# A change to a kernel

A Trainium2 kernel in raw Bass. Each change is traced through the code before it is run; then its result is given, and at the end why.

## The inputs

From the reference program:

~~~python
D_MODEL = 1024
BATCH = 1
SEQ = 2048
DEPTH = 1
CHUNK = 64
Q_BLOCK = 128
MLA_HEADS = 8
MLA_NOPE = 64
MLA_ROPE = 32
MLA_V = 64
MLA_Q_RANK = 256
MLA_KV_RANK = 128
ROPE_THETA = 10000.0
D_MLA = MLA_HEADS * MLA_V
HG_HEADS = 4
HG_DK = 128
HG_DV = 128
D_HG = HG_HEADS * HG_DV
D_MIX = D_MLA + D_HG
IN_SIZES = (MLA_Q_RANK, MLA_KV_RANK, MLA_ROPE, HG_HEADS * HG_DK, HG_HEADS * HG_DV, HG_HEADS * HG_DK, HG_HEADS * HG_DV)
IN_COLS = sum(IN_SIZES)
N_GROUPS = 4
EXPERTS_PER_GROUP = 8
N_EXPERTS = N_GROUPS * EXPERTS_PER_GROUP
TOP_K = 2
D_EXPERT = 512
MOE_BLOCK = 128
RMS_EPS = 1e-6
LN_EPS = 1e-5
ALPHA = (2.0 * DEPTH) ** 0.25
BETA = (8.0 * DEPTH) ** -0.25
kernel_name = "hybrid_mla_hgrn2_hiermoe_deepnorm"
~~~

The reference program's inputs, by name, type and shape:

~~~text
x: float32 [1, 2048, 1024]
positions: int32 [1, 2048]
w_in: float32 [1, 1024, 2464]
q_norm_g: float32 [1, 256]
w_uq: float32 [1, 256, 768]
kv_norm_g: float32 [1, 128]
w_ukv: float32 [1, 128, 1024]
mla_out_g: float32 [1, 512]
hg_lb_logits: float32 [2, 512]
hg_norm_g: float32 [1, 128]
w_out: float32 [1, 1024, 1024]
ln1_g: float32 [1, 1024]
ln1_b: float32 [1, 1024]
w_router_group: float32 [1, 1024, 4]
b_router_group: float32 [1, 4]
w_router_expert: float32 [1, 1024, 32]
b_router_expert: float32 [1, 32]
w1: float32 [1, 32, 1024, 512]
w3: float32 [1, 32, 1024, 512]
w2: float32 [1, 32, 512, 1024]
ln2_g: float32 [1, 1024]
ln2_b: float32 [1, 1024]
~~~

## The kernel

This version passes the check below. Parts that the changes do not touch are left out, as marked.

~~~python
from contextlib import ExitStack
import numpy as np
import concourse.bass as bass
from concourse import mybir
F32 = mybir.dt.float32
I32 = mybir.dt.int32
U32 = mybir.dt.uint32
F32R = mybir.dt.float32r
ALU = mybir.AluOpType
ACT = mybir.ActivationFunctionType
AX = mybir.AxisListType.X
P = 128
SEQ, DM = 2048, 1024
KT = DM // P
Q_RANK, KV_RANK, ROPE = 256, 128, 32
NOPE, VD, HEADS = 64, 64, 8
# ... lines 17 to 31 left out
C = 32
# ... lines 33 to 46 left out
        self.op, self.cell, self.sem = op, cell, sem
# ... lines 48 to 57 left out
def shape_constants():
    c = {}
    c["ident"] = np.eye(P, dtype=np.float32)
    s = np.arange(P)
    c["causal"] = ((s[:, None] <= s[None, :]) & (s[:, None] // C == s[None, :] // C)).astype(np.float32)
    c["before"] = (s[:, None] < s[None, :]).astype(np.float32)
    col = np.zeros((P, 8), np.float32)
    freq = (np.float32(10000.0) ** (-(np.arange(0, ROPE, 2, dtype=np.float32) / np.float32(ROPE)))).astype(np.float32)
    j = s % 64
    col[:, C_INVF] = freq[j % 16]
    col[:, C_TURN] = np.where(j < 32, 0.25, 0.0)
    col[:, C_RAD] = np.where(j < 32, np.pi / 2, 0.0)
    col[:, C_SIGN] = np.where((j >= 32) & (j < 48), -1.0, 1.0)
    col[:, C_REPS] = RMS_EPS
    col[:, C_LEPS] = LN_EPS
    col[:, C_PAD] = SEQ + 1 + s
# ... lines 74 to 82 stand in the diff
    row[:, R_GROUP:R_GROUP + NE] = np.arange(NE) // EPG
    row[:, R_BLOCK:R_BLOCK + P] = np.arange(P)
    c["rows"] = row
    c["token"] = (np.arange(NT)[None, :] * P + s[:, None]).astype(np.float32)
    c["restart"] = np.tile((np.arange(HG * SPAN) % C != 0).astype(np.float32), (P, 1))
    return c
def lay_out(inputs):
    a = {n: np.asarray(v) for n, v in inputs.items()}
    cols = np.concatenate([np.arange(416), np.arange(400, 416), np.arange(384, 400), np.arange(416, 2464)])
    column = lambda v: np.ascontiguousarray(v.reshape(-1, P).T)
    a["w_in"] = np.ascontiguousarray(a["w_in"][0][:, cols])
    for n in ("q_norm_g", "kv_norm_g", "hg_norm_g"):
        a[n] = column(a[n][0])
    a["mla_out_g"] = column(a["mla_out_g"][0])
# ... lines 97 to 103 stand in the diff
    a["hg_lb_logits"] = np.ascontiguousarray(a["hg_lb_logits"].reshape(2, HG, P).transpose(2, 0, 1))
    return a
def phase_0(nc, t, d):
    with ExitStack() as ctx:
        sb = lambda name, shape, dt=F32: ctx.enter_context(nc.sbuf_tensor(name, shape, dt))
        sem = lambda name: ctx.enter_context(nc.semaphore(name))
        pos_i = sb("pos_i", [P, SEQ], I32)
        ang = sb("ang", [P, SEQ])
        turns = sb("turns", [P, SEQ])
# ... lines 113 to 116 left out
        loaded = sem("const_loaded")
        steps = sem("dve0_steps")
        act_steps = sem("act0_steps")
        with nc.Block() as block:
            @block.sync
# ... lines 122 to 128 stand in the diff
                ):
                    sp.dma_start(dst, src).then_inc(loaded, 16)
                sp.dma_start(t["xt"][:], d["x"][0].rearrange("(s i p) n -> s p i n", p=P, i=2)[0]).then_inc(t["x_loaded"], 16)
# ... lines 132 to 138 stand in the diff
                nc.scalar.activation(lbe[:], lbl[:], ACT.Exp).then_inc(act_steps, 1)
                act.wait_ge(steps, 15)
                nc.scalar.activation(t["trig"][:], ang[:], ACT.Sin).then_inc(act_steps, 1)
            @block.vector
            def _(v):
                n = [0]
                def step(ins, after=True):
# ... lines 146 to 152 stand in the diff
                step(v.tensor_tensor(lbm[:], lbl[:, 0, :], lbl[:, 1, :], ALU.max))
                step(v.tensor_tensor(lbl[:, 0, :], lbl[:, 0, :], lbm[:], ALU.subtract))
                step(v.tensor_tensor(lbl[:, 1, :], lbl[:, 1, :], lbm[:], ALU.subtract))
                col = lambda c: t["cols"][:, c:c + 1]
                step(v.tensor_scalar(ang[:], ang[:], col(C_INVF), None, ALU.mult))
                step(v.tensor_scalar(turns[:], ang[:], 1.0 / (2 * np.pi), col(C_TURN), ALU.mult, ALU.add))
# ... lines 159 to 171 left out
                step(v.tensor_scalar(t["trig"][:], t["trig"][:], col(C_SIGN), None, ALU.mult))
def phase_a(nc, t, d):
    with ExitStack() as ctx:
        sb = lambda name, shape, dt=F32: ctx.enter_context(nc.sbuf_tensor(name, shape, dt))
        sems = []
        def sem(name):
            sems.append(nc.alloc_semaphore(name))
            return sems[-1]
        psum = lambda name: ctx.enter_context(nc.psum_tensor(name, [P, 512], F32))
# ... lines 181 to 213 left out
        k_turned = sem("k_turned"); kt_ready = sem("kt_ready"); a_done = sem("a_done"); a_ready = sem("a_ready")
# ... lines 215 to 219 left out
        with nc.Block() as block:
            @block.sync
            def _(sp):
                def span(m, last):
                    if not last:
                        sp.wait_ge(x_turned, m * 4 + 4)
                        sp.dma_start(xt[:], xd[m + 1]).then_inc(x_loaded, 16)
                    sp.wait_ge(r_steps, m * 3 + 3)
                    sp.dma_start(rT[:, :, bass.ds(m * SPAN, SPAN)], ot[:]).then_inc(stored, 16)
                span(0, False)
                with sp.Fori(1, NS - 1) as m:
                    span(m, False)
                span(NS - 1, True)
                sp.wait_ge(stored, 16 * NS)
            @block.tensor
            def _(pe):
# ... lines 236 to 264 left out
                def span(m, last):
# ... lines 266 to 331 left out
                    if not last:
                        pe.wait_ge(a_ready, m * 2 + 2)
# ... lines 334 to 336 left out
                    def update(c):
# ... lines 338 to 340 left out
                        for h in range(HG):
                            ins = pe.matmul(UB[c % 2][:, h * P:(h + 1) * P], kt[j * C:(j + 1) * C, i, h, :],
                                            vt[j * C:(j + 1) * C, i, h * P:(h + 1) * P], start=True, stop=True,
                                            tile_position=(j * C, 0))
# ... lines 345 to 355 left out
                    for c in range(NC):
                        i, j = divmod(c, P // C)
                        if j == 0:
                            pe.wait_ge(a_ready, m * 2 + 1 + i)
# ... lines 360 to 378 left out
            def _(act):
                def xT_part(m):
                    for n in range(0, 4, 2):
                        act.wait_ge(x_turned, m * 4 + 1 + n)
                        nc.scalar.copy(xT[:, 2 * n:2 * n + 2, :], B[(2 + n) % 4][:].rearrange("p (k n) -> p k n", k=2)).then_inc(xT_act, 1)
                xT_part(0)
                def span(m, last):
# ... lines 386 to 415 left out
                    for n, (p, b) in enumerate(((15, 2), (17, 0), (18, 1))):
                        act.wait_ge(projected, m * 18 + p)
                        nc.scalar.copy(cqr[:, n, :], B[b][:, 0:SPAN]).then_inc(c_raw, 1)
# ... lines 419 to 427 left out
                    for i in range(2):
                        act.wait_ge(k_turned, m * 2 + 1 + i)
                        nc.scalar.copy(kt[:, i], B[i][:].rearrange("p (h n) -> p h n", h=HG)).then_inc(kt_ready, 1)
                    since(act, stored, m * 16)
                    act.wait_ge(scaled, m * 3 + 3)
                    for i in range(2):
                        act.wait_ge(inter_done, m * NC + (i + 1) * NC // 2)
                        o = OB[i][:].rearrange("p (h n) -> p h n", h=HG)
                        nc.scalar.copy(ot[:, :, i * P:(i + 1) * P], o).then_inc(o_ready, 1)
# ... lines 437 to 446 left out
            def _(pool):
                nc.gpsimd.memset(state[:, 1], 0.0).then_inc(init, 1)
                nc.gpsimd.memset(lmx[:, :, NC:NC + 1], 0.0).then_inc(init, 1)
            @block.vector
            def _(v):
# ... lines 452 to 457 left out
                def span(m, last):
# ... lines 459 to 497 left out
                    v.tensor_tensor(t["krp"][0:64, bass.ds(m * SPAN, SPAN)], B[3][0:64, 0:SPAN],
                                    t["trig"][0:64, bass.ds(m * SPAN, SPAN)], ALU.mult).then_inc(kr_ready, 1)
# ... lines 500 to 502 left out
                    for i in range(2):
                        v.wait_ge(a_done, m * 2 + 1 + i)
                        v.scalar_tensor_tensor(am[:, i], B[2 + i][:].rearrange("p (h n) -> p h n", h=HG), 3.0e38,
                                               t["causal"][:].unsqueeze(1).broadcast_to([P, HG, P]),
                                               ALU.min, ALU.mult).then_inc(a_ready, 1)
# ... lines 508 to 522 left out
                    v.scalar_tensor_tensor(t["ckvn"][:, bass.ds(m * SPAN, SPAN)], cqr[:, 0, :], t["gkv"][:, 0:1],
# ... lines 524 to 539 left out
HEAD_STEPS = [list(range(NQ)) if h % 2 == 0 else list(range(NQ))[::-1] for h in range(HEADS)]
STEPS_B = [(h, q) for h in range(HEADS) for q in HEAD_STEPS[h]]
NI = len(STEPS_B)
PIECES = [[(2 * q + i) // 4 + 1 for i in range(2)] for _, q in STEPS_B]
EXP_AT = [[sum(map(sum, PIECES[:n])) + i * PIECES[n][0] for i in range(2)] for n in range(NI)]
# ... lines 545 to 560 stand in the diff
    if q > 3 or h + 1 == HEADS:
        return []
    pieces = prep_of(h + 1)
# ... lines 564 to 567 left out
def slots_in(n, i):
    if n == 0:
        return range(0)
    if n > NI:
        return range(NU, SLOTS) if i == 0 else range(0)
# ... lines 573 to 575 left out
def bank_order():
    order = [("prep", p) for p in prep_of(0)]
    for n in range(NI):
        for i in range(2):
            order += [("score", (n, i, j)) for j in range(PIECES[n][i])] + [("prep", p) for p in prep_in(n, i)]
# ... lines 581 to 588 stand in the diff
        sb = lambda name, shape, dt=F32: ctx.enter_context(nc.sbuf_tensor(name, shape, dt))
# ... lines 590 to 599 stand in the diff
        oT = sb("oT", [P, 2, 2 * P])
        a = sb("a_out", [P, 4, 2, VD])
        mx = sb("mx", [P, 4, 4])
        mxa = sb("mxa", [P, 2 * NI])
        nmx = sb("nmx", [P, 2 * NI])
        rsum = sb("rsum", [P, 2 * NI, 4])
# ... lines 606 to 613 stand in the diff
        o_copied = sem("o_copied"); o_folded = sem("o_folded"); cleared = sem("cleared"); rs_ready = sem("rs_ready"); rin_ready = sem("rin_ready")
        a_ready = sem("out_ready"); a_stored = [sem(f"out_stored{i}") for i in range(4)]
        wq_d = d["w_uq"].rearrange("g (k p) x c -> g p k x c", p=P)
        wkv_d = d["w_ukv"]
# ... lines 618 to 620 left out
        def width(n, i, j):
            return min(512, (2 * STEPS_B[n][1] + i + 1) * P - j * 512)
        def pair_halves(n, g):
            return ((0, 0), (0, 1), (1, 1)) if g == STEPS_B[n][1] else ((0, 0), (0, 1), (1, 0), (1, 1))
        with nc.Block() as block:
            @block.sync
            def _(sp):
                def weights(g):
                    if g > 1:
# ... lines 630 to 636 stand in the diff
                for name, src in (("ga", d["mla_out_g"]), ("wr", d["w_router"].rearrange("(k p) n -> p k n", p=P)),
                                  ("rb", d["b_router"].broadcast_to([P, NG + NE]))):
                    sp.dma_start(t[name][:], src).then_inc(t["c_loaded"], 16)
                for n, (h, q) in enumerate(STEPS_B):
                    if n % (2 * NQ) == NQ - 1 and 1 < h // 2 + 1 < HEADS // 2:
                        weights(h // 2 + 1)
                    sp.wait_ge(a_ready, n + 1)
                    sp.dma_start(ad[q, :, :, h * VD:(h + 1) * VD], a[:, n % 4]).then_inc(a_stored[n % 4], 16)
                for i in range(4):
                    sp.wait_ge(a_stored[i], 16 * NI // 4)
# ... lines 647 to 654 stand in the diff
                        pe.wait_ge(rope_copied, 2 * e + 2)
                        return S[e]
                    kind, who = S_ORDER[e - 4]
                    if kind == "score":
                        n, i, j = who
                        pe.wait_ge(exp_done, EXP_AT[n][i] + j + 1)
                    elif who[0] == "q":
# ... lines 662 to 668 stand in the diff
                def project(p):
                    kind, h, c = p
                    x, g = h % 2, h // 2 % 2
                    at = slice(c * 512, (c + 1) * 512)
                    if c == 0 and x == 0 and kind == "k":
# ... lines 674 to 680 stand in the diff
                    else:
                        for i in range(4):
                            ins = pe.matmul(b[:, i * P:(i + 1) * P], t["ckvn"][:, (4 * c + i) * P:(4 * c + i + 1) * P],
                                            wv[:, g], start=True, stop=True)
                    ins.then_inc(prep, 1)
                def score(n, i):
# ... lines 687 to 711 stand in the diff
                    ins.then_inc(turned, 1)
# ... lines 713 to 722 stand in the diff
                        pe.wait_ge(v_lo, V_AT[at + 1])
                    pe.wait_ge(t_hi, u + 1)
                    pe.wait_ge(t_lo, u + 1)
                    for m, (kk, w) in enumerate(((0, ph), (1, ph), (1, pl), (0, pl))):
                        narrow = kk == 1 and g == q
                        o = out[:, P:2 * P] if narrow else out
                        at = slice(2 * P, 3 * P) if narrow else slice(kk * 2 * P, (kk + 1) * 2 * P)
                        ins = pe.matmul(o, v[:, 2 * g + kk], w[:, u % RING, at], start=(g == 0 and m == 0), stop=(g == q and m == 3))
# ... lines 731 to 739 stand in the diff
                for n in range(NI + 2):
                    for i in range(2):
# ... lines 742 to 745 left out
                        for s in slots_in(n, i):
                            if s < NU:
                                turn(s)
                            if LAG <= s < NU + LAG:
                                weigh(s - LAG)
                            if s in FOLD_SLOT:
                                fold(FOLD_SLOT[s])
            @block.scalar
            def _(act):
# ... lines 755 to 770 stand in the diff
                                           b[:].rearrange("p (i x c) -> p x i c", i=4, x=2)[:, x]).then_inc(v_hi, 1)
                def exp(n, i, j):
# ... lines 773 to 779 left out
                    nc.scalar.activation(probs(n, i)[:, j * 512:j * 512 + w], S[S_AT["score", (n, i, j)] % 4][:, 0:w], ACT.Exp, scale=SCALE,
                                         bias=nmx[:, tile:tile + 1], accum_out=rsum[:, tile, j:j + 1]).then_inc(exp_done, 1)
                def cast(u):
                    act.wait_ge(turned, u + 1)
# ... lines 784 to 795 stand in the diff
                    for i in range(2):
                        slots = slots_in(n, i)
                        pieces = PIECES[n][i] if n < NI else 0
                        for k in range(max(len(slots), pieces)):
                            if k < len(slots):
                                if slots[k] < NU:
                                    cast(slots[k])
                                if slots[k] in COPY_SLOT:
                                    copy_o(COPY_SLOT[slots[k]])
                            if k < pieces:
                                exp(n, i, k)
# ... lines 807 to 812 stand in the diff
                def rope(p):
# ... lines 814 to 820 stand in the diff
                    v.wait_ge(v_hi, V_AT[PREP_NO[p] + 1])
                    for x in range(2):
                        rows = vs[:, (h + x) % 3, 4 * c:4 * c + 4]
                        v.tensor_tensor(rows[:, :, VD:2 * VD], b[:].rearrange("p (i x c) -> p x i c", i=4, x=2)[:, x],
                                        rows[:, :, 0:VD].bitcast(F32), ALU.subtract).then_inc(v_lo, 1)
# ... lines 826 to 830 left out
                def peak(n, i):
                    tile, pieces, part = 2 * n + i, PIECES[n][i], EXP_AT[n][i]
                    for j in range(pieces):
                        b, w = S[S_AT["score", (n, i, j)] % 4], width(n, i, j)
                        v.wait_ge(scored, part + j + 1)
# ... lines 836 to 841 left out
                    v.wait_ge(mx_all, tile + 1)
                    v.tensor_scalar(nmx[:, tile:tile + 1], mxa[:, tile:tile + 1], -SCALE, None, ALU.mult).then_inc(nmx_ready, 1)
# ... lines 844 to 863 stand in the diff
                for n in range(NI + 2):
                    for i in range(2):
                        if n < NI:
                            peak(n, i)
                            for p in prep_in(n, i):
                                ready(p)
# ... lines 870 to 875 stand in the diff
    with ExitStack() as ctx:
        sb = lambda name, shape, dt=F32: ctx.enter_context(nc.sbuf_tensor(name, shape, dt))
        sem = lambda name: ctx.enter_context(nc.semaphore(name))
        psum = lambda name, n=512: ctx.enter_context(nc.psum_tensor(name, [P, n], F32))
# ... lines 880 to 897 left out
        A = [psum(f"cA{i}") for i in range(1)]
        M = [psum(f"cM{i}") for i in range(4)]
        H = [psum(f"cH{i}") for i in range(2)]
# ... lines 901 to 913 left out
        w_loaded = [sem(f"wo_loaded{i}") for i in range(4)]
# ... lines 915 to 921 left out
        with nc.Block() as block:
            @block.sync
            def _(sp):
                sp.dma_start(rts[:], rT[:, :, 0:2 * P]).then_inc(r_loaded, 16)
                sp.dma_start(ap[:], ad[0]).then_inc(a_loaded, 16)
                w = d["w_out"][0].rearrange("(k p) n -> p k n", p=P)
                for n, k in enumerate(W_ORDER):
                    if n >= 4:
                        sp.wait_ge(wl_ready, n - 3)
                    sp.dma_start(words(n), w[:, k]).then_inc(w_loaded[n % 4], 16)
                sp.dma_start(xs[:], xd[0]).then_inc(x_loaded, 16)
                sp.dma_start(g1[:], d["ln1_g"].broadcast_to([P, DM])).then_inc(g_loaded, 16)
                sp.dma_start(b1[:], d["ln1_b"].broadcast_to([P, DM])).then_inc(g_loaded, 16)
                def step(m, last):
                    if not last:
                        sp.wait_ge(a_norm, m * 2 + 2)
                        sp.dma_start(ap[:], ad[m + 1]).then_inc(a_loaded, 16)
                    for i in range(2):
                        if i == 1 and not last:
                            sp.wait_ge(rl_ready, m * 2 + 2)
                            sp.dma_start(rts[:], rT[:, :, bass.ds((m + 1) * 2 * P, 2 * P)]).then_inc(r_loaded, 16)
                            sp.wait_ge(res, m * 4 + 4)
                            sp.dma_start(xs[:], xd[m + 1]).then_inc(x_loaded, 16)
                        sp.wait_ge(h_ready, m * 2 + 1 + i)
                        sp.dma_start(hd[m, i], hp[:, i]).then_inc(stored[i], 16)
                with sp.Fori(0, STEPS - 1) as m:
                    step(m, False)
                step(STEPS - 1, True)
                for i in range(2):
                    sp.wait_ge(stored[i], 16 * STEPS)
            @block.tensor
            def _(pe):
                def project(m, i):
                    if i > 0 or not isinstance(m, int) or m > 0:
                        pe.wait_ge(res, m * 4 + 2 * i - 2)
                    for part in (1, 0):
# ... lines 958 to 962 left out
                        for half in range(2):
                            at = slice(half * 512, (half + 1) * 512)
# ... lines 965 to 1013 left out
            def _(act):
                act.wait_ge(c_loaded, 3 * 16)
                def split_r(m, i):
# ... lines 1017 to 1019 left out
                    nc.scalar.copy(rh[:, i], rts[:, :, i * P:(i + 1) * P]).then_inc(rh_ready, 1)
                def turned(n, i):
                    act.wait_ge(h_turned, 2 * n + 2)
                    act.wait_ge(l_done, n)
                    nc.scalar.copy(hT[:, i, 4:8, :], H[1][:].rearrange("p (k n) -> p k n", k=4)).then_inc(hT_act, 1)
# ... lines 1025 to 1040 left out
                def step(m, first, last):
                    for i in range(2):
# ... lines 1043 to 1045 left out
                        nc.scalar.copy(ah[:, i], A[0][:].rearrange("p (k n) -> p k n", k=4)).then_inc(ah_ready, 1)
# ... lines 1047 to 1061 left out
                for n, k in enumerate(W_ORDER):
                    act.wait_ge(w_loaded[n % 4], n // 4 * 16 + 16)
                    if k < 4:
                        nc.scalar.activation(wh[:, k], words(n), ACT.Copy, scale=ga[:, k:k + 1]).then_inc(wh_ready, 1)
                    else:
                        nc.scalar.copy(wh[:, k], words(n)).then_inc(wh_ready, 1)
# ... lines 1068 to 1070 left out
            def _(pool):
                pool.wait_ge(g_loaded, 32)
                with pool.Fori(0, STEPS) as m:
                    for i in range(2):
                        pool.wait_ge(h_steps, m * 4 + 2 * i + 2)
                        nc.gpsimd.tensor_tensor(hp[:, i], hp[:, i], b1[:], ALU.add).then_inc(h_ready, 1)
            @block.vector
            def _(v):
# ... lines 1079 to 1094 left out
                def invert(m):
                    v.wait_ge(a_root, m + 1)
                    v.reciprocal(ars[:], ars[:]).then_inc(a_rs, 1)
                def step(m, first, last):
# ... lines 1099 to 1102 left out
                    for i in range(2):
# ... lines 1104 to 1108 left out
                        for half in range(2):
                            sl = slice(half * 512, (half + 1) * 512)
                            v.scalar_tensor_tensor(hp[:, i, sl], xs[:, i, sl], ALPHA, M[2 * i + half][:], ALU.mult, ALU.add).then_inc(res, 1)
                        for half in range(2):
                            v.wait_ge(res, m * 4 + 2 * i + half + 1)
                            v.bn_stats(st[:, i, half, :], hp[:, i, half * 512:(half + 1) * 512]).then_inc(stats, 1)
# ... lines 1115 to 1148 left out
def phase_d(nc, t, d):
    with ExitStack() as ctx:
        sb = lambda name, shape, dt=F32: ctx.enter_context(nc.sbuf_tensor(name, shape, dt))
        sem = lambda name: ctx.enter_context(nc.semaphore(name))
        rows = sb("d_rows", [P, 2 * NE + P])
        before = sb("d_before", [P, P])
# ... lines 1155 to 1171 left out
        loaded = sem("d_loaded"); copied = sem("residual_copied"); steps = sem("dve_d_steps"); exps = sem("d_exps"); ranks = sem("d_ranks")
        at = {}
        with nc.Block() as block:
            @block.vector
            def _(v):
# ... lines 1177 to 1186 left out
                v.wait_ge(loaded, 64)
# ... lines 1188 to 1206 left out
                step(v.tensor_tensor(both[:], oh[:, 0], oh[:, 1], ALU.add), "both")
# ... lines 1208 to 1268 left out
            def _(act):
                act.wait_ge(steps, at["gexp"])
                nc.scalar.activation(gexp[:], gexp[:], ACT.Exp).then_inc(exps, 1)
                act.wait_ge(steps, at["de"])
                nc.scalar.activation(ee[:], de[:], ACT.Exp).then_inc(exps, 1)
            @block.tensor
            def _(pe):
                pe.wait_ge(steps, at["both"])
                b = both[:].rearrange("p n e -> p (n e)")
                pe.matmul(wt[:], before[:], b, start=True, stop=True).then_inc(ranks, 1)
                pe.matmul(al[:], t["ones"][:], b, start=True, stop=True).then_inc(ranks, 1)
                pe.wait_ge(steps, at["at_blk"])
                for n in range(2 * NT):
                    ins = pe.matmul(tk[:, 0:2 * NBP], at_row[:, n], at_blk[:, n].rearrange("p f b -> p (f b)"), start=(n == 0), stop=(n == 2 * NT - 1))
                ins.then_inc(ranks, 1)
            @block.sync
            def _(sp):
                for dst, src in ((rows, "rows"), (before, "before"), (restart, "restart_tiles"), (token, "token")):
                    sp.dma_start(dst[:], d[src]).then_inc(loaded, 16)
                for n in range(4):
                    at_rows = slice(n * SEQ // 4, (n + 1) * SEQ // 4)
                    sp.dma_start(d["z"][at_rows], d["h"][at_rows]).then_inc(copied, 16)
                sp.dma_start(d["z"][SEQ:SEQ + P], d["h"][0:P]).then_inc(copied, 16)
                sp.wait_ge(copied, 16 * 5)
def phase_e(nc, t, d):
    with ExitStack() as ctx:
        sb = lambda name, shape, dt=F32: ctx.enter_context(nc.sbuf_tensor(name, shape, dt))
        sem = lambda name: ctx.enter_context(nc.semaphore(name))
        psum = lambda name, n=512: ctx.enter_context(nc.psum_tensor(name, [P, n], F32))
        class Weights:
            def __init__(self, name, k, n):
# ... lines 1300 to 1303 left out
                self.loaded = sem(name + "_loaded")
# ... lines 1305 to 1347 left out
        with nc.Block() as block:
            @block.sync
            def _(sp):
                def load(w, b, o, before):
                    e = cell(sp, "bexp", b)
                    def fetch(side):
                        if before is not None:
                            sp.wait_ge(w.hi_ready, before)
                        sp.dma_start(w.raw[:, side * w.k:(side + 1) * w.k].bitcast(F32),
                                     w.src[bass.ds(e, 1)].rearrange("o p k n -> p (o k) n")).then_inc(w.loaded, 16)
                    by_side(sp, o, fetch)
                def other(b, o, before, *ws):
                    where_new(sp, o, before, lambda o, before: [load(w, b, o, before) for w in ws])
                def stage(b):
                    if isinstance(b, int) and b == 0:
                        for w in (w1, w3, w2):
                            load(w, 0, 1, None)
                        return
                    order = Order(sp, b)
                    other(b, order.here, order.before, w1, w3)
                    if not isinstance(b, int):
                        other(b - 1, order.before, order.before2, w2)
                for name, src in (("g2", "ln2_g"), ("b2", "ln2_b")):
                    sp.dma_start(t[name][:], d[src].broadcast_to([P, DM])).then_inc(t["ln2_loaded"], 16)
                last = blocks(sp, stage)
                order = Order(sp, last)
                other(last, order.here, order.before, w2)
            @block.gpsimd
            def _(pool):
                hold = Hold("add", t["cell"], held)
                def gather(b, before):
# ... lines 1379 to 1384 left out
                    def fetch(side):
                        nc.gpsimd.indirect_dma_start(out=xg[:, side], out_offset=None, in_=d["h"],
                                                     in_offset=bass.IndirectOffsetOnAxis(ap=idx[:, side:side + 1], axis=0)).then_inc(gathered, 16)
# ... lines 1388 to 1409 left out
            def _(pe):
# ... lines 1411 to 1437 left out
                def second(b, o):
# ... lines 1439 to 1445 left out
                    for half in range(2):
                        at = slice(half * 512, (half + 1) * 512)
# ... lines 1448 to 1452 left out
                    for half in range(2):
                        at = slice(half * 512, (half + 1) * 512)
# ... lines 1455 to 1472 left out
            def split_hi(act, w, b, o=1, before=0):
                def split(o, before):
                    act.wait_ge(w.loaded, o * 16)
                    if not isinstance(b, int) or b > 0:
                        act.wait_ge(w.used, b)
                    nc.scalar.copy(w.hi[:], w.words(o).bitcast(F32)).then_inc(w.hi_ready, 1)
# ... lines 1479 to 1491 left out
            def _(act):
                def x_part(b):
                    for n in range(2):
# ... lines 1495 to 1497 left out
                        nc.scalar.copy(xh[:, 4 * n:4 * n + 4, :], four(X[n][:])).then_inc(xh_ready, 1)
# ... lines 1499 to 1504 left out
                def stage(b):
# ... lines 1506 to 1521 left out
                    nc.scalar.copy(uh[:], four(U[:])).then_inc(uh_ready, 1)
# ... lines 1523 to 1530 left out
            def _(v):
# ... lines 1532 to 1579 left out
def phase_f(nc, t, d):
    with ExitStack() as ctx:
        sb = lambda name, shape, dt=F32: ctx.enter_context(nc.sbuf_tensor(name, shape, dt))
        sem = lambda name: ctx.enter_context(nc.semaphore(name))
        g2, b2, loaded = t["g2"], t["b2"], t["ln2_loaded"]
# ... lines 1585 to 1591 left out
        with nc.Block() as block:
            @block.sync
            def _(sp):
                for i in range(NT):
                    sp.dma_start(z[:, i], zd[i]).then_inc(z_loaded[i], 16)
                for i in range(NT):
                    sp.wait_ge(done, i + 1)
                    sp.dma_start(od[i], z[:, i]).then_inc(stored, 16)
                sp.wait_ge(stored, 16 * NT)
            @block.gpsimd
            def _(pool):
                pool.wait_ge(loaded, 32)
                for i in range(NT):
                    pool.wait_ge(scaled, i + 1)
                    nc.gpsimd.tensor_tensor(z[:, i], z[:, i], b2[:], ALU.add).then_inc(done, 1)
            @block.scalar
            def _(act):
                def take_root(i):
                    act.wait_ge(aggr, i + 1)
                    nc.scalar.activation(sd[:, i:i + 1], mv[:, i, 1:2], ACT.Sqrt, bias=t["cols"][:, C_ZEPS:C_ZEPS + 1]).then_inc(root, 1)
                def norm(i):
                    act.wait_ge(factored, i * 2 + 2)
                    nc.scalar.activation(z[:, i], z[:, i], ACT.Identity, scale=rstd[:, i:i + 1], bias=nmr[:, i:i + 1]).then_inc(normed, 1)
                for i in range(NT):
                    take_root(i)
                    if i >= 1:
                        norm(i - 1)
                norm(NT - 1)
            @block.vector
            def _(v):
                hold = Hold("memset", t["cell"], held_v)
                def measure(i):
                    v.wait_ge(z_loaded[i], 16)
                    for half in range(2):
                        v.bn_stats(st[:, i, half], z[:, i, half * 512:(half + 1) * 512]).then_inc(stats, 1)
                    v.wait_ge(stats, i * 2 + 2)
                    hold(v, i)
                    v.bn_aggr(mv[:, i], st[:, i]).then_inc(aggr, 1)
                def factors(i):
                    v.wait_ge(root, i + 1)
                    v.reciprocal(rstd[:, i:i + 1], sd[:, i:i + 1]).then_inc(factored, 1)
                    v.wait_ge(factored, i * 2 + 1)
                    v.scalar_tensor_tensor(nmr[:, i:i + 1], mv[:, i, 0:1], -1.0, rstd[:, i:i + 1], ALU.mult, ALU.mult).then_inc(factored, 1)
                def gain(i):
                    v.wait_ge(normed, i + 1)
                    v.tensor_tensor(z[:, i], z[:, i], g2[:], ALU.mult).then_inc(scaled, 1)
                v.wait_ge(loaded, 32)
                for i in range(NT):
                    measure(i)
                    if i >= 1:
                        factors(i - 1)
                    if i >= 2:
                        gain(i - 2)
                factors(NT - 1)
                gain(NT - 2)
                gain(NT - 1)
def build(nc, d):
    with ExitStack() as ctx:
        t = {}
        def keep(ctx, name, shape, dt=F32):
# ... lines 1652 to 1657 stand in the diff
        t["w_in_loaded"] = [ctx.enter_context(nc.semaphore(f"w_in_loaded{i}")) for i in range(len(W_PARTS))]
        t["x_loaded"] = ctx.enter_context(nc.semaphore("x_loaded"))
        with ExitStack() as attn:
            keep(attn, "trig", [P, SEQ])
            keep(attn, "cqn", [P, 2, SEQ])
            keep(attn, "ckvn", [P, SEQ])
            keep(attn, "krp", [P, SEQ])
            for name, n in (("gq", 2), ("gkv", 1)):
                keep(attn, name, [P, n])
            with ExitStack() as proj:
                keep(proj, "wi", [P, KT, W_COLS])
                keep(proj, "restart", [P, HG * SPAN])
                keep(proj, "xt", [P, 2, DM])
                for name, n in (("ghg", 1), ("lb", HG), ("oml", HG), ("noml", HG)):
                    keep(proj, name, [P, n])
                phase_0(nc, t, d)
                phase_a(nc, t, d)
            for name, shape in (("wr", [P, KT, NG + NE]), ("rb", [P, NG + NE]), ("ga", [P, 4])):
                keep(attn, name, shape)
# ... lines 1677 to 1680 left out
def route_and_experts(nc, t, d):
    with ExitStack() as ctx:
# ... lines 1683 to 1688 left out
        t["ln2_loaded"] = ctx.enter_context(nc.semaphore("ln2_loaded"))
# ... lines 1690 to 1710 left out
~~~

## The check

Each version is built for the chip and then run in the instruction-level simulator with its race detector on. The run must end, and the outputs must be finite and agree with the reference within bounds. A version can fail by a data race, a semaphore race, a deadlock, NaN or inf, wrong values, a read of memory that it has not written, or a refusal by the build. The simulator fills memory that was never written with NaN and refuses most reads of bytes that still belong to an earlier tile. The race detector takes semaphore waits and drains, with what follows from them, as order. Queue order serves between TensorE's matmuls and transposes, except in the row-tile case below; on another engine it does not order a compute instruction's write after an earlier compute instruction's read, whatever the distance. It also counts as data races, when nothing orders them, two engines on one PSUM bank and 32-partition quadrant, reads included; two matmuls from different row tiles of one tiling mode into one bank and quadrant; and two Pool instructions in which different Q7 cores both read or both write the same 16 partitions, the cores being counted from each operand's start partition. A wait on an engine's compute instruction covers its earlier compute instructions. Most reads of SBUF or PSUM bytes last written under another tensor's name are refused, padding included.

## Change 1, to the kernel above

~~~diff
--- before.py
+++ after.py
@@ -74,9 +74,9 @@
     col[:, C_ZEPS] = LN_EPS / (ALPHA * ALPHA)
     c["cols"] = col
     fold = np.zeros((P, P), np.float32)
-    fold[:64, 64:] = (s[:64, None] % 32 == s[None, :64] % 32)
-    fold[:, :64] = (s[:, None] % 64 == s[None, :64])
+    fold[:64] = (s[:64, None] % 32 == s[None, :] % 32)
     c["fold"] = fold
+    c["stack"] = (s[:, None] % VD == s[None, :VD]).astype(np.float32)
     c["restart_tiles"] = np.tile((np.arange(NT * NE) % NT != 0).astype(np.float32), (P, 1))
     row = np.zeros((P, 2 * NE + P), np.float32)
     row[:, R_EXPERT:R_EXPERT + NE] = np.arange(NE)
@@ -97,7 +97,8 @@
     a["w_router"] = np.concatenate([a["w_router_group"][0], a["w_router_expert"][0]], axis=1)
     a["b_router"] = np.concatenate([a["b_router_group"], a["b_router_expert"]], axis=1)
     w = a["w_uq"][0].reshape(Q_RANK, HEADS, NOPE + ROPE)
-    w = w[:, :, np.concatenate([np.arange(96), np.arange(80, 96), np.arange(64, 80)])]
+    even = np.concatenate([np.arange(96), np.arange(80, 96), np.arange(64, 80)])
+    w = np.stack([w[:, h, np.roll(even, h % 2 * 64)] for h in range(HEADS)], axis=1)
     a["w_uq"] = np.ascontiguousarray(w.reshape(Q_RANK, HEADS // 2, 2, P).transpose(1, 0, 2, 3))
     w = a["w_ukv"][0].reshape(KV_RANK, HEADS // 2, 2, 2, NOPE)
     a["w_ukv"] = np.ascontiguousarray(w.transpose(1, 3, 0, 2, 4))
@@ -122,7 +123,7 @@
             def _(sp):
                 sp.dma_start(pos_i[:], d["positions"].broadcast_to([P, SEQ])).then_inc(loaded, 16)
                 for dst, src in (
-                    (t["ident"][:], d["ident"]), (t["causal"][:], d["causal"]), (t["fold"][:], d["fold"]),
+                    (t["ident"][:], d["ident"]), (t["causal"][:], d["causal"]), (t["fold"][:], d["fold"]), (t["stack"][:], d["stack"]),
                     (t["cols"][:], d["cols"]), (t["restart"][:], d["restart"]),
                     (lbl[:], d["hg_lb_logits"]), (t["gq"][:], d["q_norm_g"]),
                     (t["gkv"][:], d["kv_norm_g"]), (t["ghg"][:], d["hg_norm_g"]),
@@ -132,7 +133,7 @@
                 w = d["w_in"].rearrange("(k p) n -> p k n", p=P)
                 for (lo, hi), sem_ in zip(W_PARTS, t["w_in_loaded"]):
                     sp.dma_start(t["wi"][:, :, lo:hi], w[:, :, lo:hi]).then_inc(sem_, 16)
-                sp.wait_ge(loaded, 160)
+                sp.wait_ge(loaded, 176)
             @block.scalar
             def _(act):
                 act.wait_ge(steps, 6)
@@ -146,7 +147,7 @@
                     n[0] += 1
                     ins.then_inc(steps, 1)
                     v.wait_ge(steps, n[0])
-                v.wait_ge(loaded, 160)
+                v.wait_ge(loaded, 176)
                 step(v.tensor_copy(ang[:], pos_i[:]))
                 step(v.memset(t["ones"][:], 1.0))
                 step(v.memset(t["cell"][:], 0.0))
@@ -545,16 +546,16 @@
 UNIT_AT = [sum(q + 1 for _, q in STEPS_B[:n]) for n in range(NI + 1)]
 UNITS = [(n, g) for n in range(NI) for g in range(STEPS_B[n][1] + 1)]
 NU = len(UNITS)
-LAG, RING, FOLD_LAG = 4, 6, 2
+LAG, RING, FOLD_LAG = 4, 6, 1
 FOLD_SLOT = {UNIT_AT[n + 1] - 1 + LAG + FOLD_LAG: n for n in range(NI)}
 COPY_SLOT = {UNIT_AT[n + 1] - 1 + LAG: n for n in range(NI)}
 SLOTS = NU + LAG + FOLD_LAG
 def prep_of(h):
-    return [(kind, h, c) for c in range(4) for kind in (("k", "q", "v") if h % 2 == 0 else ("k", "q"))]
+    return [(kind, h, c) for c in range(4) for kind in (("k", "q", "v") if h % 2 == 0 else ("q",))]
 PREP = [p for h in range(HEADS) for p in prep_of(h)]
 PREP_NO = {p: n for n, p in enumerate(PREP)}
 V_AT = [sum(2 * (p[0] == "v") for p in PREP[:n]) for n in range(len(PREP) + 1)]
-K_AT = [sum(p[0] == "k" for p in PREP[:n]) for n in range(len(PREP) + 1)]
+K_AT = [sum(2 * (p[0] == "k") for p in PREP[:n]) for n in range(len(PREP) + 1)]
 Q_AT = [sum(p[0] == "q" for p in PREP[:n]) for n in range(len(PREP) + 1)]
 def prep_in(n, i):
     h, q = STEPS_B[n]
@@ -581,8 +582,6 @@
     return order
 S_ORDER = bank_order()
 S_AT = {e: n for n, e in enumerate(S_ORDER)}
-T_ORDER = [e for s in range(SLOTS + 1) for e in ([("unit", s)] if s < NU else []) + ([("fold", FOLD_SLOT[s])] if s in FOLD_SLOT else [])]
-T_AT = {e: n for n, e in enumerate(T_ORDER)}
 NTB = 2
 def phase_b(nc, t, d):
     with ExitStack() as ctx:
@@ -590,10 +589,10 @@
         sem = lambda name: ctx.enter_context(nc.semaphore(name))
         psum = lambda name, n=512: ctx.enter_context(nc.psum_tensor(name, [P, n], F32))
         wq = sb("wq", [P, 2, 2, 2, P])
-        wk = sb("wk", [P, 2, 2, NOPE])
+        wk = sb("wk", [P, 2, 2 * NOPE])
         wv = sb("wv", [P, 2, 2 * VD])
         qT = sb("qT", [P, 2, SEQ])
-        kT = sb("kT", [P, 2, SEQ])
+        kT = sb("kT", [P, 4, SEQ])
         vs = sb("v_split", [P, 3, NT, 2 * VD], F32R)
         pr = [t["krp"]] + [sb(f"pr{i}", [P, SEQ]) for i in range(3)]
         ph = sb("prT_hi", [P, RING, 512], F32R); pl = sb("prT_lo", [P, RING, 512], F32R)
@@ -606,8 +605,8 @@
         rin = sb("rin", [P, 2 * NI])
         S = [psum(f"pS{i}") for i in range(4)]
         T = [psum(f"pT{i}") for i in range(NTB)]
-        O = [psum(f"pO{i}")[:, 0:2 * P] for i in range(2)]
-        w_loaded = [sem("w_loaded0"), sem("w_loaded1")]; folded = sem("folded"); rope_copied = sem("rope_copied")
+        O = [psum(f"pO{i}") for i in range(2)]
+        w_loaded = [sem("w_loaded0"), sem("w_loaded1")]; folded = sem("folded"); rope_copied = sem("rope_copied"); rope_again = sem("rope_again")
         prep = sem("prep"); q_copied = sem("q_copied"); q_roped = sem("q_roped"); k_copied = sem("k_copied"); v_hi = sem("v_hi"); v_lo = sem("v_lo")
         scored = sem("s_scored"); masked = sem("masked"); mx_part = sem("mx_part"); mx_all = sem("mx_all"); nmx_ready = sem("nmx_ready")
         exp_done = sem("exp_done"); turned = sem("turned"); t_hi = sem("t_hi"); t_lo = sem("t_lo"); weighed = sem("weighed")
@@ -630,7 +629,7 @@
                         sp.wait_ge(prep, PREP_NO["q", 2 * g - 3, 3] + 1)
                         sp.wait_ge(prep, PREP_NO["v", 2 * g - 4, 3] + 1)
                     sp.dma_start(wq[:, g % 2], wq_d[g]).then_inc(w_loaded[g % 2], 16)
-                    sp.dma_start(wk[:, g % 2], wkv_d[g, 0]).then_inc(w_loaded[g % 2], 16)
+                    sp.dma_start(wk[:, g % 2], wkv_d[g, 0].rearrange("p x c -> p (x c)")).then_inc(w_loaded[g % 2], 16)
                     sp.dma_start(wv[:, g % 2], wkv_d[g, 1].rearrange("p x c -> p (x c)")).then_inc(w_loaded[g % 2], 16)
                 weights(0)
                 weights(1)
@@ -647,8 +646,7 @@
             @block.tensor
             def _(pe):
                 for c in range(4):
-                    ins = pe.matmul(S[c][64:128, :], t["fold"][0:64, 64:128], t["krp"][0:64, c * 512:(c + 1) * 512],
-                                    start=True, stop=True, tile_position=(0, 64))
+                    ins = pe.matmul(S[c][:], t["fold"][0:64, :], t["krp"][0:64, c * 512:(c + 1) * 512], start=True, stop=True)
                     ins.then_inc(folded, 1)
                 def free_bank(e):
                     if e < 4:
@@ -662,7 +660,7 @@
                         pe.wait_ge(q_copied, Q_AT[PREP_NO[who]] + 1)
                         pe.wait_ge(q_roped, Q_AT[PREP_NO[who]] + 1)
                     elif who[0] == "k":
-                        pe.wait_ge(k_copied, K_AT[PREP_NO[who]] + 1)
+                        pe.wait_ge(k_copied, K_AT[PREP_NO[who] + 1])
                     else:
                         pe.wait_ge(v_lo, V_AT[PREP_NO[who] + 1])
                     return S[e % 4]
@@ -674,7 +672,7 @@
                         pe.wait_ge(w_loaded[g], h // 4 * 48 + 48)
                     b = free_bank(S_AT["prep", p])
                     if kind == "k":
-                        ins = pe.matmul(b[0:64, :], wk[:, g, x, :], t["ckvn"][:, at], start=True, stop=True)
+                        ins = pe.matmul(b[:], wk[:, g], t["ckvn"][:, at], start=True, stop=True)
                     elif kind == "q":
                         for k in range(2):
                             ins = pe.matmul(b[:], wq[:, g, k, x, :], t["cqn"][:, k, at], start=(k == 0), stop=(k == 1))
@@ -687,25 +685,21 @@
                     h, q = STEPS_B[n]
                     x, at = h % 2, slice((2 * q + i) * P, (2 * q + i + 1) * P)
                     if i == 0:
-                        pe.wait_ge(k_copied, 4 * h + q // 2 + 1)
+                        if h == 2:
+                            pe.wait_ge(rope_again, 2)
+                        pe.wait_ge(k_copied, K_AT[PREP_NO["k", h - x, q // 2] + 1])
                         pe.wait_ge(q_copied, 4 * h + q // 2 + 1)
                         pe.wait_ge(q_roped, 4 * h + q // 2 + 1)
                     for j in range(PIECES[n][i]):
                         b, w = free_bank(S_AT["score", (n, i, j)]), width(n, i, j)
                         keys = slice(j * 512, j * 512 + w)
-                        pe.matmul(b[:, 0:w], qT[:, x, at], kT[:, x, keys], start=True, stop=True).then_inc(scored, 1)
-                def free_turn(e):
-                    if e >= NTB:
-                        kind, who = T_ORDER[e - NTB]
-                        if kind == "unit":
-                            pe.wait_ge(t_lo, who + 1)
-                        else:
-                            pe.wait_ge(a_ready, who + 1)
-                    return T[e % NTB]
+                        pe.matmul(b[:, 0:w], qT[:, x, at], kT[:, h % 4, keys], start=True, stop=True).then_inc(scored, 1)
                 def turn(u):
                     n, g = UNITS[u]
                     pe.wait_ge(exp_done, EXP_AT[n][1] + g // 2 + 1)
-                    b = free_turn(T_AT["unit", u])
+                    if u >= NTB:
+                        pe.wait_ge(t_lo, u - NTB + 1)
+                    b = T[u % NTB]
                     for m, (kk, i) in enumerate(pair_halves(n, g)):
                         kt = 2 * g + kk
                         ins = pe.transpose(b[:, m * P:(m + 1) * P], probs(n, i)[:, kt * P:(kt + 1) * P], t["ident"][:])
@@ -713,10 +707,10 @@
                 def weigh(u):
                     n, g = UNITS[u]
                     h, q = STEPS_B[n]
-                    out = O[n % 2]
+                    out = O[n % 2][:, 0:2 * P]
                     v = vs[:, h % 3]
                     if g == 0 and n >= 2:
-                        pe.wait_ge(o_copied, n - 1)
+                        pe.wait_ge(a_ready, n - 1)
                     if g % 2 == 0:
                         at = PREP_NO["v", h - h % 2, g // 2]
                         pe.wait_ge(v_hi, V_AT[at + 1])
@@ -731,9 +725,9 @@
                     ins.then_inc(weighed, 1)
                 def fold(n):
                     pe.wait_ge(o_copied, n + 1)
-                    b = free_turn(T_AT["fold", n])
                     for i in range(2):
-                        ins = pe.matmul(b[:, i * VD:(i + 1) * VD], oT[:, n % 2, i * P:(i + 1) * P], t["fold"][:, 0:VD], start=True, stop=True)
+                        ins = pe.matmul(O[n % 2][:, 2 * P + i * VD:2 * P + (i + 1) * VD], oT[:, n % 2, i * P:(i + 1) * P], t["stack"][:],
+                                        start=True, stop=True)
                     ins.then_inc(o_folded, 1)
                 for p in prep_of(0):
                     project(p)
@@ -755,16 +749,20 @@
                 for c in range(4):
                     act.wait_ge(folded, c + 1)
                     for x in range(2):
-                        nc.scalar.copy(kT[64:128, x, c * 512:(c + 1) * 512], S[c][64:128, :]).then_inc(rope_copied, 1)
+                        half = slice(64 - 64 * x, 128 - 64 * x)
+                        nc.scalar.copy(kT[half, x, c * 512:(c + 1) * 512], S[c][half, :]).then_inc(rope_copied, 1)
                 def copy(p):
                     kind, h, c = p
                     m, at = PREP_NO[p], slice(c * 512, (c + 1) * 512)
                     b = S[S_AT["prep", p] % 4]
                     act.wait_ge(prep, m + 1)
                     if kind == "q":
-                        nc.scalar.copy(qT[0:64, h % 2, at], b[0:64, :]).then_inc(q_copied, 1)
+                        half = slice(h % 2 * 64, h % 2 * 64 + 64)
+                        nc.scalar.copy(qT[half, h % 2, at], b[half, :]).then_inc(q_copied, 1)
                     elif kind == "k":
-                        nc.scalar.copy(kT[0:64, h % 2, at], b[0:64, :]).then_inc(k_copied, 1)
+                        for x in range(2):
+                            half = slice(x * 64, x * 64 + 64)
+                            nc.scalar.copy(kT[half, (h + x) % 4, at], b[half, :]).then_inc(k_copied, 1)
                     else:
                         for x in range(2):
                             nc.scalar.copy(vs[:, (h + x) % 3, 4 * c:4 * c + 4, 0:VD],
@@ -784,12 +782,12 @@
                     if u >= RING:
                         act.wait_ge(weighed, u - RING + 1)
                     w = len(pair_halves(*UNITS[u])) * P
-                    nc.scalar.copy(ph[:, u % RING, 0:w], T[T_AT["unit", u] % NTB][:, 0:w]).then_inc(t_hi, 1)
+                    nc.scalar.copy(ph[:, u % RING, 0:w], T[u % NTB][:, 0:w]).then_inc(t_hi, 1)
                 def copy_o(n):
                     act.wait_ge(weighed, UNIT_AT[n + 1])
                     if n >= 2:
                         act.wait_ge(o_folded, n - 1)
-                    nc.scalar.copy(oT[:, n % 2], O[n % 2]).then_inc(o_copied, 1)
+                    nc.scalar.copy(oT[:, n % 2], O[n % 2][:, 0:2 * P]).then_inc(o_copied, 1)
                 for p in prep_of(0):
                     copy(p)
                 for n in range(NI + 2):
@@ -807,6 +805,12 @@
                             if k == 0 and n < NI:
                                 for p in prep_in(n, i):
                                     copy(p)
+            @block.gpsimd
+            def _(pool):
+                pool.wait_ge(rope_copied, 8)
+                for x in range(2):
+                    half = slice(64 - 64 * x, 128 - 64 * x)
+                    nc.gpsimd.tensor_copy(kT[half, 2 + x], kT[half, x]).then_inc(rope_again, 1)
             @block.vector
             def _(v):
                 v.memset(rsum[:], 0.0).then_inc(cleared, 1)
@@ -814,7 +818,8 @@
                     kind, h, c = p
                     m, at = PREP_NO[p], slice(c * 512, (c + 1) * 512)
                     v.wait_ge(prep, m + 1)
-                    v.tensor_tensor(qT[64:128, h % 2, at], S[S_AT["prep", p] % 4][64:128, :], t["trig"][64:128, at], ALU.mult).then_inc(q_roped, 1)
+                    half = slice(64 - h % 2 * 64, 128 - h % 2 * 64)
+                    v.tensor_tensor(qT[half, h % 2, at], S[S_AT["prep", p] % 4][half, :], t["trig"][half, at], ALU.mult).then_inc(q_roped, 1)
                 def split_v(p):
                     kind, h, c = p
                     b = S[S_AT["prep", p] % 4]
@@ -844,20 +849,21 @@
                 def rest(u):
                     w = len(pair_halves(*UNITS[u])) * P
                     v.wait_ge(t_hi, u + 1)
-                    v.tensor_tensor(pl[:, u % RING, 0:w], T[T_AT["unit", u] % NTB][:, 0:w], ph[:, u % RING, 0:w].bitcast(F32),
+                    v.tensor_tensor(pl[:, u % RING, 0:w], T[u % NTB][:, 0:w], ph[:, u % RING, 0:w].bitcast(F32),
                                     ALU.subtract).then_inc(t_lo, 1)
-                def divide(n):
-                    h, q = STEPS_B[n]
+                def invert(n):
                     both = slice(2 * n, 2 * n + 2)
                     v.wait_ge(exp_done, EXP_AT[n][1] + PIECES[n][1])
                     v.tensor_reduce(rin[:, both], rsum[:, both], AX, ALU.add).then_inc(rs_ready, 1)
                     v.wait_ge(rs_ready, n + 1)
                     v.reciprocal(rin[:, both], rin[:, both]).then_inc(rin_ready, 1)
+                def divide(n):
+                    both = slice(2 * n, 2 * n + 2)
                     v.wait_ge(rin_ready, n + 1)
                     v.wait_ge(o_folded, n + 1)
                     if n >= 4:
                         v.wait_ge(a_stored[n % 4], 16 * (n // 4))
-                    v.tensor_tensor(a[:, n % 4], T[T_AT["fold", n] % NTB][:, 0:2 * VD].rearrange("p (i c) -> p i c", i=2),
+                    v.tensor_tensor(a[:, n % 4], O[n % 2][:, 2 * P:2 * P + 2 * VD].rearrange("p (i c) -> p i c", i=2),
                                     rin[:, both].unsqueeze(2).broadcast_to([P, 2, VD]), ALU.mult).then_inc(a_ready, 1)
                 for p in prep_of(0):
                     ready(p)
@@ -870,6 +876,8 @@
                         for s in slots_in(n, i):
                             if s < NU:
                                 rest(s)
+                            if s in COPY_SLOT:
+                                invert(COPY_SLOT[s])
                             if s in FOLD_SLOT:
                                 divide(FOLD_SLOT[s])
 def phase_c(nc, t, d):
@@ -1652,6 +1660,7 @@
             t[name] = ctx.enter_context(nc.sbuf_tensor(name, shape, dt))
         for name in ("ident", "fold", "causal", "ones"):
             keep(ctx, name, [P, P])
+        keep(ctx, "stack", [P, VD])
         keep(ctx, "cols", [P, 8])
         keep(ctx, "cell", [P, 8])
         keep(ctx, "lg", [P, NT, NG + NE])
~~~

### Trace

1. The hunks, in order.
- `fold` becomes a 64-row selector over all 128 columns. New constant `stack` is [128, 64].
- `lay_out` rolls odd heads' w_uq columns by 64.
- Phase 0 adds one `stack` DMA; the waits go from 160 to 176.
- FOLD_LAG goes 2→1. Odd heads prepare only "q". K_AT counts 2 per "k".
- T_ORDER and T_AT go.
- `wk` is flattened, `kT` goes from 2 to 4 slots, `O` becomes whole banks, and `rope_again` is new.
- Fold matmuls, k projections, score waits, `turn`, `weigh` and `fold` change on TensorE.
- The rope, k and q copies change on ScalarE. Two Pool copies are new.
- On VectorE `rope` uses a head-dependent half, and `divide` splits into `invert` and `divide`.
- `build` keeps `stack`.

2. Constants. `fold[:64] = (s[:64, None] % 32 == s[None, :] % 32)` is (64, 128), so it fits. The matmul `S[c][:], t["fold"][0:64, :], krp[0:64]` gives row m = krp[m%32] + krp[m%32+32] on all 128 rows. `stack` row s, column c is 1 where s%64 == c, which is the old `fold[:, :64]`. DMAs on `loaded`: pos_i plus ident, causal, fold, stack, cols, restart, lbl, gq, gkv, ghg = 11, and 11 × 16 = 176. VectorE and SP both wait for all of it.

3. Head layout. `even` has 96+16+16 = 128 entries, nope at 0–63 and rope at 64–127. `np.roll(even, 64)` puts rope at 0–63 and nope at 64–127 for odd h. The stack on axis 1 gives (256, 8, 128), and the reshape holds. For odd h, q copy takes `half` 64:128 (nope) and `rope` takes 0:64 with `trig[0:64]`. The trig columns depend on `j = s % 64` only, so both halves carry the same factors. ScalarE and VectorE read one bank here, but partitions 0–63 and 64–127 are different quadrants.

4. K. w_ukv[g, 0] is [128, x, 64], so flattened `wk` yields rows 0–63 for x=0 and 64–127 for x=1. The copy puts them in kT[0:64, h%4] and kT[64:128, (h+1)%4]. For h=2 these are slots 2 and 3. Rope rows: x=0 writes kT[64:128, 0], x=1 writes kT[0:64, 1]; Pool fills kT[64:128, 2] and kT[0:64, 3]. Nope and rope fill each slot without overlap.

5. Is every kT byte written and ordered before the first score? `free_bank` for e=0..3 waits `rope_copied` up to 8, and the 12 pieces of prep_of(0) use those entries before any score. Slots 0 and 1 are therefore ordered. Slots 2 and 3: at h=2 PE waits `rope_again` 2, the sum of the two Pool increments; h=3, 6, 7 follow on PE. Pool itself waits `rope_copied` 8. Its two copies touch partitions 64–127 and 0–63, so no two Q7 cores share a partition. No PSUM operand is involved. Closed.

6. Can a later k copy overwrite keys still being read? ("k", 4, c) is projected during h=3 and goes to slots 0 and 1. ScalarE waits `prep`, a PE increment issued after all scores of heads 0 and 1, which a wait covers. Head 3 is reading slot 3. ("k", 6, c) during h=5 writes 2 and 3 while head 5 reads slot 1. No overlap.

7. Counts. K_AT adds 2 per k. Score waits K_AT[PREP_NO["k", h-x, q//2]+1]: for h=0, q=0 that is 2; for h=1, q=7 it is 8; for h=2, q=0 it is 10. The bank is freed with the same +1 form, hence after both copies. q still increments once per piece, so 4h + q//2 + 1 holds. Each weights reload waits for ("q", 2g-3, 3), which comes after the k pieces of head 2g-4. The split of the four odd pieces over steps is on left-out lines of `prep_in`, which the diff leaves as they were and which already took lists of 8 and 12.

8. T banks. Only units use them now: `turn(u)` waits t_lo ≥ u-1, which is `rest(u-2)`, and that in turn waited for the cast. For u=2 it is t_lo 1. Closed.

9. O banks: does fold's start=True destroy an open accumulation? Order for step n: weigh, `weighed`, copy_o, `o_copied` n+1, fold(n) in columns 256–383, `o_folded` n+1, divide, `a_ready` n+1. weigh of n+2 at g=0 waits a_ready n+1. The Trainium skill's PSUM page says a start matmul clears the bank's bits, not its data; at fold time columns 0–255 are finished and copied. The next weigh starts with its own start. The three engines never meet on the bank.

10. Does that new wait deadlock? fold(n) is at slot UNIT_AT[n+1]+4; the first weigh of n+2 is at slot UNIT_AT[n+2]+4. The tightest case is a one-unit step n+1, such as n+1=16 (q=0): fold(15) is in slot s, the weigh of 17 in s+1. On VectorE divide(15) follows rest(s), which needs cast(s) and turn(s), both before slot s+1 on PE. cast(s) needs weigh(s-6), at slot s-2. copy_o(15) at s-1 needs the weigh in PE's slot s-1. No cycle. The last fold slot is NU+4, below SLOTS = NU+5.

11. `invert(n)` at COPY_SLOT, UNIT_AT[n+1]+3, precedes divide(n) one slot later. It waits for all exps of step n, which the turns already needed. When invert(16) falls in divide(15)'s slot, it comes first and touches other `rin` columns; divide's rin_ready wait is 16, already reached. `oT` reuse still waits o_folded n-1.

12. Space. `kT` adds 16 KiB. Attention tensors are about 41 KiB, phase_b tensors about 134 KiB with the new kT, and listed persistent ones about 5 KiB: near 180 KiB, well under the roughly 208 KiB the Trainium skill's SBUF page leaves. PSUM is 4+2+2 = 8 banks, as before.

13. Legality. `fold` and `stack` matmuls keep N ≤ 512 in one bank. `divide` has one PSUM input. The qT multiply's SBUF and PSUM inputs start on the same partition.

14. No fault was found. The riskiest new access is fold(n) sharing the accumulator bank with weigh; `pe.wait_ge(a_ready, n - 1)` together with FOLD_LAG 1 closes both the overwrite and the cycle. The forecast is a pass.

Verdict before the run: it passes the check (chance of passing: 89 in 100).

### Result

The version passed the check. It also gave the right result on a Trainium2 chip.

## Why change 1 passed

A near version deadlocked:

~~~text
DeadlockException: Deadlock detected!
simulate(): machine quiescent with 5 timeline(s) still parked — deadlock:
  Core 0: PE waits for DVE, DVE waits for PE.
  The program has branches, so an instruction said to be still to come may never run.
  Core 0: PE is stuck at I-3420 (EventSemaphore, just before kernel.py:724): out_ready (Sem136) is 14 and must be >= 15. DVE I-9642 (TensorTensor, kernel.py:866) would add 1, but comes 1 instruction after I-9641, where DVE is stuck; 49 more instructions would add to it.
[cut]
~~~

From that version to this one:

~~~diff
--- before.py
+++ after.py
@@ -547,5 +547,5 @@
 UNITS = [(n, g) for n in range(NI) for g in range(STEPS_B[n][1] + 1)]
 NU = len(UNITS)
-LAG, RING, FOLD_LAG = 4, 6, 2
+LAG, RING, FOLD_LAG = 4, 6, 1
 FOLD_SLOT = {UNIT_AT[n + 1] - 1 + LAG + FOLD_LAG: n for n in range(NI)}
 COPY_SLOT = {UNIT_AT[n + 1] - 1 + LAG: n for n in range(NI)}
~~~

The easiest place to break is the new sharing of the O bank. `weigh` opens step n with `pe.wait_ge(a_ready, n - 1)`, so fold and divide of step n-2 must be finished first. TensorE issues its queue in order, and within a slot `weigh` comes before `fold`.

With `LAG, RING, FOLD_LAG = 4, 6, 1`, fold(14) falls in slot UNIT_AT[15] + 4 = 75. The first weigh of step 16, unit 72, falls in slot 76. The fold is therefore issued first.

The near version has FOLD_LAG 2. Step 15 (q=0) has only one unit, so fold(14) lands in slot 76 too, behind the weigh that waits for it. The message agrees: out_ready is 14 and must reach 15, which is n - 1 for n = 16. The one DVE TensorTensor plus 49 more instructions that would raise it are the divides of steps 14 to 63. DVE is likely held by `v.wait_ge(o_folded, n + 1)`; the printed message does not name that semaphore.

The deciding rule, that a wait cannot be met by work queued behind it on the same engine, follows from the code's issue order and is shown by the message.

The trace in hindsight. The forecast was right. Step 10 decided it: it placed fold(n) at UNIT_AT[n+1]+4, one slot before the first weigh of n+2 even when step n+1 has one unit. Its example, fold(15) in slot 76 against the weigh of 17 in slot 77, is as tight as fold(14) against the weigh of 16, where the near version stopped. Step 9 closed the bank sharing through `a_ready`. 

Step 7 left the spread of the four odd pieces to left-out lines of `prep_in`. Step 10's "No cycle" also leaned on unseen lines, since `slots_in` and the place of the scores in TensorE's loop are partly left out. The passing run settles both doubts for the checker, and the correct chip result agrees.

To carry over. When a result moves into the accumulator's own bank and the next user of that bank waits for its consumer, compute the issue slot of producer and waiter for the shortest step, including their order within one slot.
